# A change to a kernel

A Trainium2 kernel in raw Bass. Each change is traced through the code before it is run; then its result is given, and at the end why.

## The inputs

From the reference program:

~~~python
D_MODEL = 1024
BATCH = 1
SEQ = 512
DEPTH = 2
DEC_BATCH = 8
DEC_SEQ = 8
PAST_LEN = 4096
PAGE_SIZE = 128
H_RET = 4
DK_RET = D_MODEL // 8
DV_RET = D_MODEL // 4
D_RET_QK = H_RET * DK_RET
D_RET_V = H_RET * DV_RET
RET_CHUNK = 128
ROPE_BASE = 10000.0
D_LRU = D_MODEL
N_LRU_BLOCKS = 8
LRU_BLOCK = D_LRU // N_LRU_BLOCKS
CONV_W = 4
RG_C = 8.0
D_FF = 4 * D_MODEL
NORM_EPS = 1e-6
GN_EPS = 1e-5
D_IN = 2 * D_RET_QK + 2 * D_RET_V + 2 * D_LRU + 2 * D_MODEL
kernel_name = 'hybrid_retention_rglru_adaln_step'
_drawn_inputs = setup_inputs
def setup_inputs(seed: int = 0) -> dict:
    key = jax.random.key(seed)
    ks = jax.random.split(key, 32)
    f32 = jnp.float32
    def nrm(k, shape, scale):
        return jax.random.normal(k, shape, f32) * scale
    u = jax.random.uniform(ks[20], (DEPTH, D_LRU), f32, 0.9, 0.999)
    a0 = u ** (1.0 / RG_C)
    lru_lambda = jnp.log(a0) - jnp.log1p(-a0)
    return {
        'x_prompt': nrm(ks[0], (BATCH, SEQ, D_MODEL), 1.0),
        'x_sample': nrm(ks[1], (DEC_BATCH, DEC_SEQ, D_MODEL), 1.0),
        'c_prompt': nrm(ks[2], (BATCH, D_MODEL), 1.0),
        'c_sample': nrm(ks[3], (DEC_BATCH, D_MODEL), 1.0),
        'state_ret': nrm(ks[4], (DEPTH, DEC_BATCH, H_RET, DK_RET, DV_RET), 0.5),
        'state_lru': nrm(ks[5], (DEPTH, DEC_BATCH, D_LRU), 0.5),
        'state_conv': nrm(ks[6], (DEPTH, DEC_BATCH, CONV_W - 1, D_LRU), 1.0),
        'w_ada': nrm(ks[7], (DEPTH, D_MODEL, 6 * D_MODEL), 0.5 * D_MODEL ** -0.5),
        'b_ada': nrm(ks[8], (DEPTH, 6 * D_MODEL), 0.01),
        'norm1_g': 1.0 + nrm(ks[9], (DEPTH, D_MODEL), 0.02),
        'norm2_g': 1.0 + nrm(ks[10], (DEPTH, D_MODEL), 0.02),
        'w_in': nrm(ks[11], (DEPTH, D_MODEL, D_IN), D_MODEL ** -0.5),
        'w_proj_ret': nrm(ks[12], (DEPTH, D_RET_V, D_MODEL), D_RET_V ** -0.5),
        'w_proj_lru': nrm(ks[13], (DEPTH, D_LRU, D_MODEL), D_LRU ** -0.5),
        'w_out': nrm(ks[14], (DEPTH, D_MODEL, D_MODEL), D_MODEL ** -0.5),
        'conv_w': nrm(ks[15], (DEPTH, CONV_W, D_LRU), CONV_W ** -0.5),
        'conv_b': nrm(ks[16], (DEPTH, D_LRU), 0.01),
        'w_rg_a': nrm(ks[17], (DEPTH, N_LRU_BLOCKS, LRU_BLOCK, LRU_BLOCK), LRU_BLOCK ** -0.5),
        'b_rg_a': nrm(ks[18], (DEPTH, D_LRU), 0.01),
        'w_rg_x': nrm(ks[19], (DEPTH, N_LRU_BLOCKS, LRU_BLOCK, LRU_BLOCK), LRU_BLOCK ** -0.5),
        'b_rg_x': nrm(ks[21], (DEPTH, D_LRU), 0.01),
        'lru_lambda': lru_lambda,
        'w_mlp1': nrm(ks[22], (DEPTH, D_MODEL, D_FF), D_MODEL ** -0.5),
        'w_mlp2': nrm(ks[23], (DEPTH, D_FF, D_MODEL), D_FF ** -0.5),
        'final_g': 1.0 + nrm(ks[24], (D_MODEL,), 0.02),
    }
def setup_inputs(seed=0):
    import zlib
    import numpy as np
    out = dict(_drawn_inputs(seed))
    spreads = {}
    factors = {'norm2_g': 4.523, 'b_rg_a': 38.392, 'b_rg_x': 8.0, 'final_g': 8.224}
    for name, (base, spread) in spreads.items():
        noise = np.random.default_rng([zlib.crc32(name.encode()), seed]).standard_normal(out[name].shape)
        drawn = base * np.exp(spread * noise) if base else spread * noise
        out[name] = __import__('jax').numpy.asarray(drawn.astype(out[name].dtype))
    for name, factor in factors.items():
        out[name] = (out[name] * factor).astype(out[name].dtype)
    return out
~~~

## The kernel

This version passes the check below. Parts that the changes do not touch are left out, as marked.

~~~python
from contextlib import ExitStack
import numpy as np
import concourse.bass as bass
from concourse import mybir
F32 = mybir.dt.float32
F32R = mybir.dt.float32r
ALU = mybir.AluOpType
ACT = mybir.ActivationFunctionType
DM, SEQ, DEPTH, DB, DS, PAST = 1024, 512, 2, 8, 8, 4096
HEADS, DK, DV, CHUNK = 4, 128, 256, 128
GELU_CUBE = 0.044715
NORM_EPS, GN_EPS, DEC_W = 1e-6, 1e-5, 4
KT = DM // 128
COLS = 32
HALVES = 64
HALF_P, HALF_S = SEQ // 2, DB * DS // 2
HALF = HALF_P + HALF_S
TOK = 2 * HALF
GROUPS = 1 + DB
ADA_COLS = 6 * DM
ADA_GROUPS = ADA_COLS // 512
ADA_PROLOGUE = 4
ADA_PAIRS = ADA_GROUPS // 2
PAIR = 16
ADA_ORDER = ((0, 1), (0, 0), (0, 2), (0, 4), (0, 3), (0, 5), (1, 1), (1, 0), (1, 2), (1, 4), (1, 3), (1, 5))
# ... lines 26 to 31 stand in the diff
PART = HALF // STRIPS
PAD = DEC_W - 1
STRIP = PAD + SEQ + DB * (PAD + DS)
TAPS = STRIP - PAD
AT_Q, AT_K, AT_V = 0, 4, 8
AT_MA, AT_G, AT_XL, AT_GL, _, AT_MB, AT_LRU, AT_OUT = (16 + 8 * n for n in range(8))
# ... lines 38 to 72 left out
S_BADA, S_G1, S_G2, S_CW, S_CB, S_BA, S_BX, S_LAM, NSMALL = 0, 48, 56, 64, 96, 104, 112, 120, 128
# ... lines 74 to 82 left out
def one(buf, m):
    return buf[:, bass.ds(m, 1), :].rearrange("p o (a b) -> p (o a) b", a=2)
def prompt(tile):
    return tile[:, :, 0:HALF_P]
def sample(tile):
    return tile[:, :, HALF_P:HALF]
def build(nc, stream, ada_in, x_in, c_in, small_in, fg_in, h0_in, conv_in, wrg_in, state_in, const_in,
          y_out, ret_p_out, lru_out, conv_out, ret_s_out):
    ctx = ExitStack()
    with ctx:
        at = [(nc.sbuf_base + 31) // 32 * 32]
        def place(name, shape, dt=F32, offset=None):
            size = int(np.prod(shape[1:])) * 4
            if offset is None:
                offset = at[0]
                at[0] += (size + 31) // 32 * 32
                assert at[0] <= nc.sbuf_usable_end, (name, at[0])
            t = nc.alloc_sbuf_tensor_at(name, shape, dt, offset=offset)
            offs[name] = offset
            return t
        offs = {}
# ... lines 104 to 107 left out
        weight_h = place("weight_h", [128, 4, 1024], F32R)
        weight_l = place("weight_l", [128, 4, 1024], F32R)
        x = place("x", [128, KT, TOK])
        h_hi = place("h_hi", [128, KT, TOK], F32R)
        h_lo = place("h_lo", [128, KT, TOK], F32R)
# ... lines 113 to 116 left out
        o_t = place("o_t", [128, KT, TOK], F32, offs["b_hi"])
        tmp = place("tmp", [128, 8, TOK])
        side = place("side", [128, 2, 672])
        v_tok = place("v_tok", [128, SEQ // 128, DM], F32, offs["tmp"])
        v_s = place("v_s", [128, DM], F32, offs["side"])
        lo = offs["b_lo"]
        ada_raw = [place(f"ada_raw{n}", [128, 1024], F32, offs["mix"] + n * 4096) for n in range(4)]
        ada_row = place("ada_row", [128, 512], F32, offs["mix"] + 4 * 4096)
        two_raw = [place(f"two_raw{n}", [128, 1024], F32, at_byte) for n, at_byte in
# ... lines 126 to 131 stand in the diff
        t3_hi, t3_lo, t2_hi, t2_lo, t4_hi, t4_lo = (
            place(f"t{n}_{part}", [128, 4, HALF], F32R, at_byte) for n, part, at_byte in
            ((3, "hi", offs["qk"]), (3, "lo", offs["qk"] + quad), (2, "hi", offs["qk"] + 2 * quad), (2, "lo", offs["qk"] + 3 * quad),
             (4, "hi", offs["tmp"] + 2 * quad), (4, "lo", offs["tmp"] + 3 * quad)))
        f3, f2, f4 = (place(f"f{n}", [128, 4, HALF], F32, offs[f"t{n}_lo"]) for n in (3, 2, 4))
        g3, g2, g4 = (place(f"g{n}", [128, 4, HALF], F32, offs[f"t{n}_hi"]) for n in (3, 2, 4))
        h_lo_f = place("h_lo_f", [128, KT, TOK], F32, offs["h_lo"])
        on_p = place("on_p", [128, 2, DV], F32, offs["tmp"] + 4 * 4096)
# ... lines 140 to 156 left out
        small = place("small", [128, DEPTH, NSMALL])
# ... lines 158 to 160 left out
        ada = place("ada", [128, 6 * KT, GROUPS])
        ada_sum = place("ada_sum", [128, KT, GROUPS])
        scale1 = place("scale1", [128, KT, GROUPS])
# ... lines 164 to 177 left out
        def cst(name, rows=128):
# ... lines 179 to 191 left out
        misc = ctx.enter_context(nc.psum_tensor("misc", [128, 4, 512], F32))
# ... lines 193 to 195 left out
        h_split, l_split, tile_done, acc_free = sem("h_split"), sem("l_split"), sem("tile_done"), sem("acc_free")
        small_loaded, const_loaded = sem("small_loaded"), sem("const_loaded")
        params_loaded, setup_act, setup_dve = sem("params_loaded"), sem("setup_act"), sem("setup_dve")
        c_loaded = sem("c_loaded")
        x_loaded, tables_loaded, act_squares = sem("x_loaded"), sem("tables_loaded"), sem("act_squares")
        tap_ready = sem("tap_ready")
        ada_loaded = [sem(f"ada_loaded{n}") for n in range(4)]
        first_loaded = [ada_loaded] + [[sem(f"first_loaded{g}_{n}") for n in range(4)] for g in range(1, ADA_PROLOGUE + 1)]
        two_loaded = [sem(f"two_loaded{n}") for n in range(4)]
        ada_used, ada_copied = sem("ada_used"), sem("ada_copied")
        ada_turned, ada_out_ready, ada_ready, scales_ready = sem("ada_turned"), sem("ada_out_ready"), sem("ada_ready"), sem("scales_ready")
        squares_ready, square_chain, mean_ready, std_ready = sem("squares_ready"), sem("square_chain"), sem("mean_ready"), sem("std_ready")
        rstd_ready, xn_ready, h_rounded, h_ready = sem("rstd_ready"), sem("xn_ready"), sem("h_rounded"), sem("h_ready")
# ... lines 209 to 229 left out
        first_samples = sem("first_samples")
        bias_chain = sem("bias_chain")
        half_done, x_last, last_chain = sem("half_done"), sem("x_last"), sem("last_chain")
        y_done, y_rest, stored, waited = sem("y_done"), sem("y_rest"), sem("stored"), sem("waited")
# ... lines 234 to 239 left out
        scaled, s_scaled, spread, spread_kept = sem("scaled"), sem("s_scaled"), sem("spread"), sem("spread_kept")
# ... lines 241 to 250 left out
        spread_p, spread_s = misc[:, 0:2, 0:HALF_P], misc[:, 0:2, HALF_P:HALF]
        def samples(tile):
            return tile[:].rearrange("p k (a c) -> p k a c", a=2)[:, :, :, HALF_P:HALF]
        def part_s(part):
            return h_s[:, :, part, :].rearrange("p k (a c) -> p k a c", a=2)
        def by_sample(tile):
            return samples(tile).rearrange("p k a (b t) -> p k a b t", t=DS)
        def to_samples(rows):
            return rows[:, :, 1:GROUPS].rearrange("p k (a b) -> p k a b", a=2).unsqueeze(4).to_broadcast([128, KT, 2, DB // 2, DS])
# ... lines 260 to 267 left out
        def rounded(n):
            return n * 9 + 1
        def column(tile, m):
            return tile[:, m:m + 1, 0:1].rearrange("p o a -> p (o a)")
# ... lines 272 to 277 left out
        def unit_source(u):
            first, second = unit_blocks(u)
# ... lines 280 to 288 left out
        def _(sp):
            def load(t, slot):
                sp.dma_start(raw[:, slot, :], stream[bass.ds(t, 1)].rearrange("o p n -> (o p) n")).then_inc(raw_loaded[slot], 16)
            def load_range(lay, first, count):
                with sp.Fori(0, count // 4) as i:
                    for j in range(4):
                        sp.wait_ge(l_split, lay * LAYER_TILES + i * 4 + (first + j + 1))
                        load(lay * RAW_TILES + i * 4 + (first + j + 4), j)
            def load_ada(n, before):
                for j in range(4):
                    sp.wait_ge(ada_used, before * 4 + j + 1)
                    sp.dma_start(ada_raw[j][:], ada_in[n * 4 + j]).then_inc(ada_loaded[j], 16)
            def load_into(n, slots, loaded):
                for j in range(4):
                    sp.dma_start(slots[j][:], ada_in[n * 4 + j]).then_inc(loaded[j], 16)
            def load_step(lay, t):
                sp.wait_ge(l_split, lay * LAYER_TILES + (t + 1))
# ... lines 306 to 313 stand in the diff
            for dst, src in [(fg[:], fg_in), (lru_c[:], h0_in), (conv_c[:], conv_in)]:
                sp.dma_start(dst, src).then_inc(params_loaded, 16)
            for t in range(2):
                sp.dma_start(wrg[:, t, :], wrg_in[t]).then_inc(wrg_loaded[t], 16)
            for lay in range(DEPTH):
# ... lines 319 to 330 left out
                sp.wait_ge(m_split, lay * KT + KT)
# ... lines 332 to 336 left out
                for qt in range(QUARTERS):
                    for t in range(16):
                        if qt and t < 8:
                            sp.wait_ge(unit_low, fast_round(lay, qt) * UNITS + (3, 6, 10, 14)[t // 2])
                        else:
                            sp.wait_ge(l_split, lay * LAYER_TILES + (AT_MLP + t if qt == 0 else second_tile(qt) + t - 8) + 1)
# ... lines 343 to 346 left out
                        if lay == 0 and qt == QUARTERS - 1 and t == 7:
                            sp.dma_start(tables[:], const_in[:, NFIRST:NCONST]).then_inc(tables_loaded, 16)
                        if lay == 0 and qt == QUARTERS - 1 and t == 10:
                            load_into(ADA_JOINT[2] + 2, first_raw[4], first_loaded[4])
                            load_into(ADA_JOINT[2] + 3, first_raw[3], first_loaded[3])
                            load_into(ADA_JOINT[2] + 1, two_raw, two_loaded)
                            load_ada(ADA_JOINT[2], ADA_JOINT[2] - 1)
            for h, m in ((0, 0), (0, 2), (0, 4), (1, 2), (1, 6)):
                if h or m < 4:
                    sp.wait_ge(y_done, 3 + m + 2 if h else min(m + 2, 3))
                if not h and m:
                    sp.wait_ge(y_rest, m - 1)
                sp.dma_start(y_out[:, h, m:m + 2, :], y_half[:, h, m:m + 2, :]).then_inc(stored, 16)
        @block.scalar
        def _(act):
            A = nc.scalar.activation
            for one_more in start_at_1["act"]:
                act.sem_inc(one_more, 1)
# ... lines 365 to 371 stand in the diff
            c_raw, c_sig, c_silu = (tmp[:, n, 0:KT * GROUPS] for n in range(3))
            A(c_sig, c_raw, ACT.Sigmoid).then_inc(setup_act, 1)
            act.wait_ge(small_loaded, 16)
            lam = small[:, :, S_LAM:S_LAM + KT]
            e_abs, e_neg = tmp[:, 3, 0:16].rearrange("p (l k) -> p l k", l=2), tmp[:, 4, 0:16]
            A(e_abs, lam, ACT.Abs).then_inc(setup_act, 1)
            act.wait_ge(setup_act, 2)
            A(e_neg, tmp[:, 3, 0:16], ACT.Exp, scale=-1.0).then_inc(setup_act, 1)
            def split_h(lay, off, i, j):
                act.wait_ge(tile_done, lay * LAYER_TILES + i * 4 + (off + j + 1))
                act.wait_ge(raw_loaded[(j + 2) % 4], lay * (RAW_TILES * 4) + i * 16 + 16 * (off // 4 + (j + 2) // 4 + 1))
                A(weight_h[:, j % 2, :], raw[:, (j + 2) % 4, :], ACT.Copy).then_inc(h_split, 1)
            def copied(lay, off, i, j):
                act.wait_ge(acc_free, lay * LAYER_TILES + i * 4 + (off + j + 3))
            def ada_row_out(p):
                act.wait_ge(ada_used, p * 8 + 8)
                if p and p - 1 not in ADA_SUMMED:
                    act.wait_ge(ada_ready, p + 2)
                A(ada_row[:], misc[:, 2 + p % 2, :], ACT.Copy).then_inc(ada_copied, 1)
            def ada_sum_out(p):
                act.wait_ge(ada_turned, p + 1)
                act.wait_ge(ada_ready, p + 2)
# ... lines 394 to 397 left out
                A(ada_sum[:].rearrange("p (g q) c -> p g q c", g=2), pair[:, :, :, 0:GROUPS], ACT.Copy).then_inc(ada_out_ready, 1)
# ... lines 399 to 401 left out
            def norm_std(n):
                act.wait_ge(mean_ready, n + 1)
                A(std, misc[:, 0, 0:HALF], ACT.Sqrt, bias=eps_n[:]).then_inc(std_ready, 1)
            def scale_tile(m, scale):
                A(prompt(one(tmp, m)), prompt(one(x, m)), ACT.Identity, scale=column(scale, m)).then_inc(scaled, 1)
            def load_root_table():
# ... lines 408 to 418 stand in the diff
                scale_tile(KT - 1, scale)
                norm_std(n)
                ada_row_out(group // 2)
                ada_sum_out(group // 2)
                act.wait_ge(ada_ready, NORM_SHIFT[n] + 2)
                if n == 2:
                    act.wait_ge(ada_used, (group + 3) * 4)
                high(n, shift_at)
                ada_row_out(group // 2 + 1)
            for lay in range(DEPTH):
                if lay == 0:
                    act.wait_ge(x_loaded, 16)
                    for m in range(0, KT, 2):
                        A(qk[:, m, :], x[:, m, :], ACT.Square).then_inc(act_squares, 1)
                    act.wait_ge(c_cleared, 1)
                    load_root_table()
# ... lines 435 to 448 stand in the diff
                    if lay == 1 and t == 2:
                        ada_sum_out(ADA_JOINT[2] // 2 + 1)
                    if lay == 0 and 2 <= t < 10:
                        p = (ADA_PROLOGUE + (t - 2) // 2) // 2
                        if t % 4 == 0:
                            ada_row_out(p)
                        elif t % 4 == 1:
                            ada_sum_out(p)
                for t in range(AT_V):
# ... lines 458 to 464 stand in the diff
                    if j % 4 == 3:
                        for c in range(4):
                            act.wait_ge(v_done, lay * 8 + j - 3 + c + 1)
# ... lines 468 to 482 left out
                for t in range(8):
# ... lines 484 to 492 left out
                    A(one(mix, zero + t), one(mix, zero + t), ACT.Sigmoid).then_inc(ma_ready, 1)
                    act.wait_ge(mv_ready, n + 1)
                    A(gstd[:], mv[:, :, 1], ACT.Sqrt, bias=eps_g[:]).then_inc(gstd_ready, 1)
# ... lines 496 to 499 left out
                def round_gated(m):
                    act.wait_ge(g_gated, lay * 8 + m + 1)
                    A(one(b_hi, m), one(tmp, m), ACT.Copy).then_inc(g_rounded, 1)
                for i in range(2):
                    for j in range(4):
# ... lines 505 to 513 left out
                        A(one(tmp, zero + m), acc[j % 2][:, :, 0:HALF], ACT.Sigmoid).then_inc(g_sig, 1)
# ... lines 515 to 517 left out
                        if j % 2 == 0:
                            act.wait_ge(s_mv_ready, n + 1)
                            A(gstd[:, 0:1], mv[:, 0, 1:2], ACT.Sqrt, bias=eps_g[:]).then_inc(s_gstd_ready, 1)
# ... lines 521 to 528 left out
                for m in range(KT):
                    n, a, strip = lay * 8 + m, acc[m % 2][:, :, 0:HALF], side[:, m % 2, 0:STRIP]
                    act.wait_ge(tile_done, lay * LAYER_TILES + (AT_XL + m + 1))
# ... lines 532 to 540 left out
                    A(taps[:, 0:TAPS], strip[:, 0:TAPS], ACT.Identity, scale=small[:, lay, S_CW + m:S_CW + m + 1],
                      bias=small[:, lay, S_CB + m:S_CB + m + 1]).then_inc(tap_ready, 1)
                    if m < 2:
                        round_gated(6 + m)
                def gate_tanh(m):
                    lm, slot = lay * 8 + m, m % 2
# ... lines 547 to 790 left out
            def keep_spread():
                act.wait_ge(spread, 2 * DEPTH + 1)
# ... lines 793 to 800 left out
            for h, m, ready, count in ((1, 0, y_done, 5), (0, 6, y_rest, 5), (1, 4, y_done, 9)):
                act.wait_ge(ready, count)
# ... lines 803 to 809 left out
        def _(dve):
# ... lines 811 to 821 left out
            V.tensor_tensor(c_act[:, :, PAIR:PAIR + GROUPS], c_raw, c_sig, ALU.mult).then_inc(setup_dve, 1)
# ... lines 823 to 842 left out
            dve.wait_ge(x_loaded, 16)
# ... lines 844 to 846 left out
            def first_split(t):
                dve.wait_ge(raw_loaded[t], 16)
                V.tensor_copy(weight_h[:, t, :], raw[:, t, :]).then_inc(h_split, 1)
                dve.wait_ge(h_split, t + 1)
                V.tensor_tensor(weight_l[:, t, :], raw[:, t, :], weight_h[:, t, :].bitcast(F32), ALU.subtract).then_inc(l_split, 1)
            def split_l(lay, off, i, j):
                dve.wait_ge(h_split, lay * LAYER_TILES + i * 4 + (off + j + 3))
                V.tensor_tensor(weight_l[:, j % 2, :], raw[:, (j + 2) % 4, :], weight_h[:, j % 2, :].bitcast(F32), ALU.subtract).then_inc(l_split, 1)
            def done(lay, off, i, j):
                dve.wait_ge(tile_done, lay * LAYER_TILES + i * 4 + (off + j + 1))
            def copied(lay, off, i, j):
                dve.wait_ge(acc_free, lay * LAYER_TILES + i * 4 + (off + j + 3))
            def root(n):
                dve.wait_ge(std_ready, n + 1)
                V.reciprocal(rstd, std).then_inc(rstd_ready, 1)
# ... lines 862 to 877 stand in the diff
                    V.scalar_tensor_tensor(prompt(one(h_lo, m)), prompt(one(tmp, m)), column(ada, m + shift_at), prompt(one(h_hi, m)).bitcast(F32),
# ... lines 879 to 899 stand in the diff
                def gains(lay, scale, seg, g_at):
                    gb = small[:, bass.ds(lay, 1), g_at:g_at + KT].rearrange("p o k -> p (o k)").unsqueeze(2).to_broadcast([128, KT, GROUPS])
                    V.scalar_tensor_tensor(scale[:], ada[:, seg * KT:(seg + 1) * KT, :], 1.0, gb, ALU.add, ALU.mult).then_inc(scales_ready, 1)
                if lay == 0:
# ... lines 904 to 913 stand in the diff
                    norm(2, scale1, 0)
                    dve.wait_ge(tables_loaded, 32)
                for off, factor in ((AT_Q, 1.0), (AT_K, DK ** -0.5)):
                    for j in range(4):
# ... lines 918 to 928 left out
                for j in range(8):
                    if j % 4 == 3:
                        half = j // 4
                        v_half = v_s[0:NB_S, half * 512:half * 512 + 512]
                        done(lay, AT_V, 0, j)
                        V.tensor_copy(v_half, misc[NB_S:2 * NB_S, half, :]).then_inc(v_odd, 1)
                        dve.wait_ge(v_odd, lay * 2 + half + 1)
                        V.tensor_tensor(v_half, misc[0:NB_S, half, :], v_half, ALU.add).then_inc(v_ready, 1)
                        cols = slice(half * 512, half * 512 + 512)
                        dve.wait_ge(v_ready, lay * 2 + half + 1)
                        V.tensor_copy(v_s_hi[:, cols], v_half).then_inc(sample_rounded, 1)
                        dve.wait_ge(sample_rounded, lay * 6 + half + 1)
                        V.tensor_tensor(v_s_lo[:, cols], v_half, v_s_hi[:, cols].bitcast(F32), ALU.subtract).then_inc(sample_split, 1)
                    split_l(lay, AT_V, 0, j)
                for i in range(2):
                    for c in range(4):
# ... lines 945 to 952 left out
                        V.tensor_copy(one(mix, i * 4 + c), acc[c % 2][:, :, 0:HALF]).then_inc(acc_free, 1)
# ... lines 954 to 971 left out
                def split_gated(m):
                    dve.wait_ge(g_rounded, lay * 8 + m + 1)
                    V.tensor_tensor(one(o_lo, m), one(tmp, m), one(b_hi, m).bitcast(F32), ALU.subtract).then_inc(o_split, 1)
# ... lines 975 to 1055 left out
                def scans(m):
# ... lines 1057 to 1063 left out
                    first = lambda b: sample(b).rearrange("p a (b t) -> p a b t", t=DS)[:, :, :, 0]
# ... lines 1065 to 1258 left out
                for qt in range(QUARTERS):
                    if qt == 0:
                        with dve.Fori(0, 2) as i:
                            for j in range(4):
# ... lines 1263 to 1267 left out
                                V.tensor_tensor(one(b_lo, m), tmp[:, 2 + j % 2, :].rearrange("p (a b) -> p a b", a=2), one(b_hi, m).bitcast(F32), ALU.subtract).then_inc(u_split, 1)
                    else:
                        fast_low(qt)
                    if qt == QUARTERS - 1 and lay == 0:
                        dve.wait_ge(ada_ready, ADA_ORDER.index((1, 1)) + 1 + 2)
                        gains(lay + 1, scale1, 1, S_G1)
                    dve.wait_ge(ada_ready, ADA_ORDER.index((lay, 5)) + 1 + 2)
# ... lines 1275 to 1285 left out
            def last_add(h):
# ... lines 1287 to 1290 left out
                else:
                    dve.wait_ge(tile_done, DEPTH * LAYER_TILES)
# ... lines 1293 to 1303 left out
            def last_product(h, m):
                if h:
                    dve.wait_ge(spread, 2 * DEPTH + 2)
                else:
                    dve.wait_ge(spread_kept, 1)
                dve.wait_ge(scaled, 2 * DEPTH * KT + (m + 1 if m < KT - 1 else KT + h))
                V.tensor_tensor(strips_of_half(y_half[:, h, m, :]), strips_of_half(tmp[:, m, half_cols(h)]), misc[:, :, h * PART:(h + 1) * PART], ALU.mult).then_inc(y_done, 1)
# ... lines 1311 to 1319 left out
        def _(pool):
            G = nc.gpsimd
            def sum_squares(wait, chain, between=None):
                for m in range(KT - 1):
                    if m == 5 and between is not None:
                        between()
                    wait(m)
                    if m == 0:
                        G.tensor_tensor(qk[:, 0, :], x[:, m, :], x[:, m, :], ALU.mult).then_inc(square_chain, 1)
                        continue
                    G.tensor_tensor(qk[:, 1, :], x[:, m, :], x[:, m, :], ALU.mult).then_inc(square_chain, 1)
                    pool.wait_ge(square_chain, chain + m * 2)
                    G.tensor_tensor(qk[:, 0, :], qk[:, 0, :], qk[:, 1, :], ALU.add).then_inc(square_chain, 1)
                    pool.wait_ge(square_chain, chain + m * 2 + 1)
                pool.sem_inc(squares_ready, 1)
            def add_bias(p):
                at_layer, seg = ADA_ORDER[p]
# ... lines 1337 to 1342 stand in the diff
                by_feature = lambda t: t.rearrange("p (g q) c -> p g q c", g=2)
                turned = ada_row[:].rearrange("p (q s g c) -> p s g q c", q=4, s=4, g=2)
                done = sum(3 for before in range(p) if before not in ADA_SUMMED)
                G.tensor_tensor(by_feature(dst), turned[:, 0, :, :, 0:GROUPS], by_feature(bias), ALU.add).then_inc(bias_chain, 1)
                for strip in range(1, 4):
                    pool.wait_ge(bias_chain, done + strip)
                    G.tensor_tensor(by_feature(dst), by_feature(dst), turned[:, strip, :, :, 0:GROUPS], ALU.add).then_inc(bias_chain if strip < 3 else ada_ready, 1)
            pool.sem_inc(ada_ready, 2)
# ... lines 1351 to 1353 left out
            for lay in range(DEPTH):
# ... lines 1355 to 1362 left out
                for i in range(2):
                    for c in range(4):
# ... lines 1365 to 1367 left out
                        cols = slice((c // 2) * HALF + (c % 2) * CHUNK, (c // 2) * HALF + (c % 2) * CHUNK + CHUNK)
# ... lines 1369 to 1384 left out
                def gate_head(h):
                    pool.wait_ge(s_o_t_ready, lay * 4 + h + 1 + 1)
                    for m in (2 * h, 2 * h + 1):
                        pool.wait_ge(acc_free, lay * LAYER_TILES + (AT_G + m + 3))
                        G.tensor_tensor(one(tmp, m), one(tmp, m), one(o_t, m), ALU.mult).then_inc(g_gated, 1)
# ... lines 1390 to 1398 left out
                for qt in range(QUARTERS):
                    for j in range(8 if qt == 0 else 0):
                        pool.wait_ge(acc_free, lay * LAYER_TILES + (AT_MLP + j + 3))
                        G.tensor_tensor(tmp[:, 2 + j % 2, :], tmp[:, j % 2, :], tmp[:, j % 2, :], ALU.mult).then_inc(u_ready, 1)
# ... lines 1403 to 1411 left out
            pool.wait_ge(scaled, 2 * DEPTH * KT + KT)
            for m in range(3, KT):
                G.tensor_tensor(y_half[:, 0, m, :], tmp[:, m, half_cols(0)], qk[:, 3, half_cols(0)], ALU.mult).then_inc(y_rest, 1)
        @block.tensor
        def _(pe):
# ... lines 1417 to 1419 left out
            def stream_tile(lay, off, i, j, rhs_hi, rhs_lo, ready=None, order=range(KT)):
# ... lines 1421 to 1437 left out
                last.then_inc(tile_done, 1)
# ... lines 1439 to 1444 left out
            def mean_square(n):
                pe.wait_ge(squares_ready, n + 1)
                for h in range(2):
                    rows, cols = strips_of(h)
                    M(misc[rows, 0, 0:HALF], mean_w[:, 0:HALVES], qk[:, 0, cols], start=True, stop=False)
                pe.wait_ge(act_squares, KT // 2 + n)
                for h in range(2):
                    rows, cols = strips_of(h)
                    last = M(misc[rows, 0, 0:HALF], mean_w[:, 0:HALVES], qk[:, 1, cols], start=False, stop=True)
                last.then_inc(mean_ready, 1)
            def spread_root(n):
                pe.wait_ge(rstd_ready, n + 1)
                for h in range(2):
                    rows, _ = strips_of(h)
                    last = M(misc[:, h, 0:HALF], pick[rows, :], rstd[rows, :], start=True, stop=True)
                last.then_inc(spread, 1)
            def first_mean():
                pe.wait_ge(squares_ready, 1)
                pe.wait_ge(act_squares, KT // 2)
                for m in range(KT):
                    for h in range(2):
                        rows, cols = strips_of(h)
                        last = M(misc[rows, 0, 0:HALF], mean_w[:, 0:HALVES], qk[:, m, cols], start=(m == 0), stop=(m == KT - 1))
                last.then_inc(mean_ready, 1)
# ... lines 1469 to 1490 stand in the diff
                on_low(0)
                on_high(1, KT // 2)
# ... lines 1493 to 1499 stand in the diff
                    for j in range(4):
                        pe.wait_ge(loaded[j], loads * 16 + 16)
                        for kk in range(2):
                            k = 2 * j + kk
                            cols = slice(COLS * (k % 4), COLS * (k % 4 + 1))
# ... lines 1505 to 1511 stand in the diff
                    pe.wait_ge(const_loaded, 16)
                    for q in range(4):
                        if p not in ADA_SUMMED:
                            last = nc.tensor.transpose(misc[:, 2 + p % 2, q * 128:(q + 1) * 128], ada_row[:, q * 128:(q + 1) * 128], ident)
                            continue
                        last = M(misc[:, 2 + p % 2, q * 96:(q + 1) * 96], ada_row[:, q * 128:(q + 1) * 128], strips, start=True, stop=True)
                    last.then_inc(ada_turned, 1)
                def joint(which):
                    n, before = ADA_JOINT[which], {1: 5, 2: 10, 3: 11}[which]
                    def spread_and_turn():
                        spread_root(which)
                        turn(n // 2)
                    ada_group(n, before)
                    mean_square(which)
                    ada_group(n + 1, which - 1, two_raw, two_loaded)
                    third, fourth = (1, 2) if which % 2 else (4, 3)
                    loads = which // 2 + 1 if which % 2 else 0
# ... lines 1529 to 1541 stand in the diff
                    if lay == 1 and t == 2:
                        turn(ADA_JOINT[2] // 2 + 1)
                    if lay == 0 and 2 <= t < 10:
                        n = ADA_PROLOGUE + (t - 2) // 2
                        if t % 2 == 0:
                            ada_group(n, n - ADA_PROLOGUE + 1)
                        elif t % 4 == 1:
                            turn(n // 2)
                first_pair(lay, AT_Q, 2 * lay)
                for t in range(2, AT_V):
                    stream_tile(lay, AT_Q, 0, t, h_hi, h_lo)
                    ada_between(t)
                def v_chunk(j, c):
                    first, last_k = j % 4 == 0, j % 4 == 3
                    cols = slice((c // 2) * HALF + (c % 2) * CHUNK, (c // 2) * HALF + (c % 2) * CHUNK + CHUNK)
# ... lines 1557 to 1567 left out
                def v_samples(j):
                    first, last_k, k = j % 4 == 0, j % 4 == 3, 2 * (j % 4)
# ... lines 1570 to 1577 left out
                for j in range(8):
# ... lines 1579 to 1587 left out
                    last.then_inc(tile_done, 1)
# ... lines 1589 to 1635 left out
                def sample_updates(n, first, v_cols):
                    pe.wait_ge(sample_split, lay * 6 + 2 + n % 4 + 1)
                    for q in range(2):
                        for c, (kd, v) in enumerate(((kd_hi, v_s_hi), (kd_hi, v_s_lo), (kd_lo, v_s_hi))):
                            for half in range(2):
                                rows = slice(COLS * half, COLS * (half + 1))
# ... lines 1642 to 1772 left out
            def last_spread(h):
                pe.wait_ge(rstd_ready, 2 * DEPTH + h + 1)
                for q in range(STRIPS):
                    rows = slice(COLS * q, COLS * (q + 1))
                    last = M(misc[:, q, h * PART:(h + 1) * PART], pick[rows, :], last_rstd(h)[rows, :], start=True, stop=True)
                last.then_inc(spread, 1)
# ... lines 1779 to 1783 left out
            last_half(1, KT // 2, KT // 2).then_inc(tile_done, 1)
# ... lines 1785 to 1787 left out
def constants():
# ... lines 1789 to 1793 left out
    half = DK // 2
# ... lines 1795 to 1831 left out
def behind_prompt(a):
    return np.ascontiguousarray(np.concatenate([np.zeros_like(a[:, :, :1]), a], axis=2))
def kernel(**inputs):
# ... lines 1835 to 1838 left out
    for l in range(DEPTH):
        z = a["w_in"][l]
        cut = lambda lo, hi: tiles(z[:, lo:hi])
        w += [cut(0, 1024), token_major(z[:, 1024:2048]), cut(5120, 6144), cut(2048, 3072), cut(3072, 4096), np.stack([cut(4096, 5120), tiles(a["w_proj_ret"][l])], axis=1).reshape(-1, 128, 1024),
              cut(6144, 7168), tiles(a["w_proj_lru"][l]), tiles(a["w_out"][l])]
        w1, w2 = tiles(a["w_mlp1"][l]), a["w_mlp2"][l]
        for q in range(QUARTERS):
# ... lines 1846 to 1852 stand in the diff
    small = np.concatenate([
        a["b_ada"].reshape(DEPTH, 48, 128), a["norm1_g"].reshape(DEPTH, KT, 128), a["norm2_g"].reshape(DEPTH, KT, 128),
        a["conv_w"].reshape(DEPTH, DEC_W * KT, 128)] + [a[n].reshape(DEPTH, KT, 128) for n in ("conv_b", "b_rg_a", "b_rg_x", "lru_lambda")], axis=1)
    w_rg = np.concatenate([a["w_rg_a"], a["w_rg_x"]], axis=3).reshape(DEPTH * KT, 128, 256)
    arrays = {
        "stream": stream,
        "ada_in": w_ada,
        "x_in": np.ascontiguousarray(np.concatenate([xp, xs], axis=3).reshape(128, KT, TOK)),
        "c_in": np.ascontiguousarray(per_feature(np.concatenate([a["c_prompt"], a["c_sample"]])).reshape(128, KT * GROUPS)),
        "small_in": np.ascontiguousarray(small.transpose(2, 0, 1)),
# ... lines 1863 to 1865 left out
        "wrg_in": np.concatenate([w_rg, w_rg[:2]]),
# ... lines 1867 to 1879 left out
    rows = lambda t: t.transpose(2, 3, 1, 0).reshape(-1, DM)
# ... lines 1881 to 1885 left out
~~~

## The check

Each version is built for the chip and then run in the instruction-level simulator with its race detector on. The run must end, and the outputs must be finite and agree with the reference within bounds. A version can fail by a data race, a semaphore race, a deadlock, NaN or inf, wrong values, a read of memory that it has not written, or a refusal by the build. The simulator fills memory that was never written with NaN and refuses most reads of bytes that still belong to an earlier tile.

## Change 1, to the kernel above

~~~diff
--- before.py
+++ after.py
@@ -26,6 +26,7 @@
 ADA_JOINT = {1: 8, 2: 16, 3: 20}
 ADA_MLP = 12
 ADA_SUMMED = (0, 1, 4, 10)
+GAINS_A, SCALED_A, HIGH_A, SUM_A, HIGH_B = range(1, 6)
 NORM_SHIFT = [ADA_ORDER.index(pair) + 1 for pair in ((0, 0), (0, 3), (1, 0), (1, 3))]
 NB_S = DB * DS
 STRIPS = 4
@@ -126,6 +127,8 @@
                    enumerate([offs["qk"] + 2 * TOK * 4 + q * 4096 for q in range(3)] + [offs["side"]])]
         first_raw = [ada_raw] + [[place(f"first_raw{g}_{q}", [128, 1024], F32, offs[home] + q * 4096) for q in range(4)]
                                  for g, home in ((1, "b_hi"), (2, "b_lo"), (3, "h_lo"), (4, "h_hi"))]
+        early_raw = first_raw[0:3] + [[place(f"early_raw{q}", [128, 1024], F32, offs[home] + slot * 4096)
+                                       for q, (home, slot) in enumerate((("weight_h", 2), ("weight_h", 3), ("weight_l", 2), ("weight_l", 3)))]]
         x_part = place("x_part", [128, 2, NB_S], F32, offs["side"] + 4608)
         kept_sums = place("kept_sums", [128, 2, 2, HALF], F32, offs["side"])
         quad = 4 * HALF * 4
@@ -306,8 +309,9 @@
                 if t >= AT_V:
                     sp.wait_ge(tile_done, lay * LAYER_TILES + (t + 1))
                 load(lay * RAW_TILES + (t + 4), t % 4)
+            sp.dma_start(x[:], x_in).then_inc(x_loaded, 16)
             for n in range(ADA_PROLOGUE):
-                load_into(n, first_raw[n], first_loaded[n])
+                load_into(n, early_raw[n], first_loaded[n])
             for t in (2, 3):
                 load(t, t)
             sp.dma_start(tables[:], const_in[:, NFIRST:NCONST]).then_inc(tables_loaded, 16)
@@ -365,7 +369,6 @@
             act.dma_start(tmp[:, 0, 0:KT * GROUPS], c_in).then_inc(c_loaded, 16)
             act.dma_start(small[:], small_in).then_inc(small_loaded, 16)
             act.dma_start(const[:], const_in[:, 0:NFIRST]).then_inc(const_loaded, 16)
-            act.dma_start(x[:], x_in).then_inc(x_loaded, 16)
             for t in range(2):
                 act.dma_start(raw[:, t, :], stream[t]).then_inc(raw_loaded[t], 16)
             act.wait_ge(c_loaded, 16)
@@ -408,11 +411,23 @@
                 A(gstd[:, 0:1], eps_n[:], ACT.Sqrt)
             def high(n, shift_at):
                 for m in range(KT):
-                    act.wait_ge(xn_ready, n * 9 + (m + 2 if n and m else m + 1))
+                    act.wait_ge(xn_ready, n * 9 + (m + 2 if m else 1))
                     A(prompt(one(h_hi, m)), prompt(one(tmp, m)), ACT.Identity, bias=column(ada, m + shift_at)).then_inc(h_rounded, 1)
-                    if m == 0 and n:
+                    if m == 0:
                         act.wait_ge(xn_ready, n * 9 + 2)
                         A(samples(h_hi), samples(tmp), ACT.Copy).then_inc(h_rounded, 1)
+            def first_high(half):
+                act.wait_ge(ada_ready, half + 1 + 2)
+                if half:
+                    act.wait_ge(scales_ready, 1)
+                else:
+                    act.wait_ge(first_samples, GAINS_A)
+                for m in range(4 * half, 4 * half + 4):
+                    act.wait_ge(xn_ready, m + 1)
+                    A(prompt(one(h_hi, m)), prompt(one(tmp, m)), ACT.Identity, bias=column(ada, m), scale=column(scale1, m)).then_inc(h_rounded, 1)
+                for m in range(4 * half, 4 * half + 4):
+                    act.wait_ge(h_rounded, m + 1)
+                    A(prompt(one(tmp, m)), prompt(one(tmp, m)), ACT.Identity, bias=column(ada, m), scale=column(scale1, m)).then_inc(scaled, 1)
             def joint(n, scale, shift_at):
                 group = ADA_JOINT[n]
                 square_last(n)
@@ -435,14 +450,10 @@
                     norm_std(0)
                     ada_row_out(0)
                     ada_sum_out(0)
-                    act.wait_ge(scales_ready, 1)
-                    for m in range(KT):
-                        if m == 6:
-                            ada_row_out(1)
-                        scale_tile(m, scale1)
+                    first_high(0)
+                    ada_row_out(1)
                     ada_sum_out(1)
-                    act.wait_ge(ada_ready, 2 + 2)
-                    high(0, 0)
+                    first_high(1)
                 else:
                     joint(2, scale1, 0)
                 def ada_between(t):
@@ -458,7 +469,7 @@
                     split_h(lay, AT_Q, 0, t)
                     ada_between(t)
                     if t == 2:
-                        act.wait_ge(h_ready, lay * 2 * 9 + 1)
+                        act.wait_ge(h_ready, lay * 2 * 9 + (1 if lay else 9))
                         A(part_s(0), samples(h_hi), ACT.Copy)
                         A(part_s(1), samples(h_lo), ACT.Copy).then_inc(h_s_ready, 1)
                 for j in range(8):
@@ -862,16 +873,9 @@
             def scale_samples(n, source, scale):
                 V.tensor_tensor(by_sample(tmp), by_sample(source), to_samples(scale), ALU.mult).then_inc(s_scaled, 1)
             def shift_samples(n, shift_at):
-                if n == 0:
-                    V.tensor_tensor(by_sample(h_hi), by_sample(tmp), to_samples(ada[:, shift_at:shift_at + KT, :]), ALU.add).then_inc(first_samples, 1)
-                    dve.wait_ge(first_samples, 1)
                 V.tensor_tensor(by_sample(tmp), by_sample(tmp), to_samples(ada[:, shift_at:shift_at + KT, :]), ALU.add).then_inc(xn_ready, 1)
             def low(n, shift_at):
-                if n == 0:
-                    dve.wait_ge(first_samples, 1)
-                    dve.wait_ge(xn_ready, 9)
-                else:
-                    dve.wait_ge(h_rounded, rounded(n))
+                dve.wait_ge(h_rounded, rounded(n))
                 V.tensor_tensor(samples(h_lo), samples(tmp), samples(h_hi).bitcast(F32), ALU.subtract).then_inc(h_ready, 1)
                 for m in range(KT):
                     dve.wait_ge(h_rounded, rounded(n) + m)
@@ -879,21 +883,59 @@
                                            ALU.add, ALU.subtract).then_inc(h_ready, 1)
             def norm(n, scale, shift_at):
                 scale_samples(n, x, scale)
-                if n:
-                    root(n)
+                root(n)
                 dve.wait_ge(s_scaled, 2 * n + 1)
                 dve.wait_ge(spread, n + 1)
                 V.tensor_tensor(samples(tmp), samples(tmp), spread_s.unsqueeze(1).to_broadcast([128, KT, 2, HALF_S]), ALU.mult).then_inc(s_scaled, 1)
                 for m in range(KT):
                     dve.wait_ge(scaled, n * KT + m + 1)
                     V.tensor_tensor(prompt(one(tmp, m)), prompt(one(tmp, m)), spread_p, ALU.mult).then_inc(xn_ready, 1)
-                    if m == (0 if n else KT - 1):
+                    if m == 0:
                         dve.wait_ge(s_scaled, 2 * n + 2)
                         dve.wait_ge(ada_ready, NORM_SHIFT[n] + 2)
                         shift_samples(n, shift_at)
                 if n % 2 == 0:
-                    dve.wait_ge(ada_used, (ADA_JOINT[n] if n else 0) * 4 + 16)
+                    dve.wait_ge(ada_used, ADA_JOINT[n] * 4 + 16)
                 low(n, shift_at)
+            def first_norm():
+                def feature_half(tile, half):
+                    return tile[:, 4 * half:4 * half + 4]
+                def scale_and_shift(half):
+                    cols = lambda tile: by_sample(tile)[:, 4 * half:4 * half + 4]
+                    of_half = lambda rows: to_samples(rows)[:, 4 * half:4 * half + 4]
+                    rows = slice(4 * half, 4 * half + 4)
+                    gb = small[:, 0:1, S_G1 + 4 * half:S_G1 + 4 * half + 4].rearrange("p o k -> p (o k)").unsqueeze(2).to_broadcast([128, 4, GROUPS])
+                    dve.wait_ge(ada_ready, half + 1 + 2)
+                    gains_done, scaled_done = ((first_samples, GAINS_A), (first_samples, SCALED_A)) if half == 0 else ((scales_ready, 1), (s_scaled, 2))
+                    V.scalar_tensor_tensor(scale1[:, rows, :], ada[:, KT + 4 * half:KT + 4 * half + 4, :], 1.0, gb, ALU.add, ALU.mult).then_inc(gains_done[0], 1)
+                    dve.wait_ge(*gains_done)
+                    dve.wait_ge(s_scaled, 1)
+                    V.tensor_tensor(cols(tmp), cols(tmp), of_half(scale1), ALU.mult).then_inc(scaled_done[0], 1)
+                    dve.wait_ge(*scaled_done)
+                    high_at = (HIGH_A, HIGH_B)[half]
+                    V.tensor_tensor(cols(h_hi), cols(tmp), of_half(ada[:, 0:KT, :]), ALU.add).then_inc(first_samples, 1)
+                    dve.wait_ge(first_samples, high_at)
+                    sum_done = ((first_samples, SUM_A), (xn_ready, 9))[half]
+                    V.tensor_tensor(cols(tmp), cols(tmp), of_half(ada[:, 0:KT, :]), ALU.add).then_inc(sum_done[0], 1)
+                    dve.wait_ge(*sum_done)
+                    last = V.tensor_tensor(samples(h_lo)[:, rows], samples(tmp)[:, rows], samples(h_hi)[:, rows].bitcast(F32), ALU.subtract)
+                    if half == 0:
+                        last.then_inc(h_ready, 1)
+                def normal(half):
+                    for m in range(4 * half, 4 * half + 4):
+                        V.tensor_tensor(prompt(one(tmp, m)), prompt(one(x, m)), spread_p, ALU.mult).then_inc(xn_ready, 1)
+                def first_low(half):
+                    for m in range(4 * half, 4 * half + 4):
+                        dve.wait_ge(scaled, m + 1)
+                        V.tensor_tensor(prompt(one(h_lo, m)), prompt(one(tmp, m)), prompt(one(h_hi, m)).bitcast(F32), ALU.subtract).then_inc(h_ready, 1)
+                dve.wait_ge(spread, 1)
+                V.tensor_tensor(samples(tmp), samples(x), spread_s.unsqueeze(1).to_broadcast([128, KT, 2, HALF_S]), ALU.mult).then_inc(s_scaled, 1)
+                normal(0)
+                scale_and_shift(0)
+                normal(1)
+                first_low(0)
+                scale_and_shift(1)
+                first_low(1)
             for lay in range(DEPTH):
                 dve.wait_ge(x_mlp, lay * 32 + 1)
                 carry(dve)
@@ -904,10 +946,7 @@
                     first_split(0)
                     first_split(1)
                     root(0)
-                    dve.wait_ge(ada_ready, 1 + 2)
-                    gains(lay, scale1, 1, S_G1)
-                    dve.wait_ge(scales_ready, 1)
-                    norm(0, scale1, 0)
+                    first_norm()
                     dve.wait_ge(tables_loaded, 16)
                     dve.wait_ge(params_loaded, 16 * 3)
                 else:
@@ -1337,6 +1376,11 @@
                 pool.wait_ge(ada_out_ready, p + 1)
                 bias = small[:, bass.ds(at_layer, 1), seg * KT:(seg + 1) * KT].rearrange("p o q -> p (o q)").unsqueeze(2).to_broadcast([128, KT, GROUPS])
                 dst = ada[:, seg * KT:(seg + 1) * KT, :]
+                if p < 2:
+                    at_half = lambda t: t.rearrange("p (s h q) c -> p s h q c", s=2, h=2)[:, :, p, :, :]
+                    both = small[:, 0:1, 0:2 * KT].rearrange("p o q -> p (o q)").unsqueeze(2).to_broadcast([128, 2 * KT, GROUPS])
+                    G.tensor_tensor(at_half(ada[:, 0:2 * KT, :]), ada_sum[:].rearrange("p (s q) c -> p s q c", s=2), at_half(both), ALU.add).then_inc(ada_ready, 1)
+                    return
                 if p in ADA_SUMMED:
                     G.tensor_tensor(dst, ada_sum[:], bias, ALU.add).then_inc(ada_ready, 1)
                     return
@@ -1469,22 +1513,35 @@
             def first_pair(lay, off, n):
                 pe.wait_ge(l_split, lay * LAYER_TILES + off + 2)
                 pe.wait_ge(acc_free, lay * LAYER_TILES + off + 2)
-                def on_high(j, first):
-                    for k in range(first, first + KT // 2):
+                def on_high(j, first, count=KT // 2):
+                    for k in range(first, first + count):
                         if j == 0:
                             pe.wait_ge(h_rounded, rounded(n) + k)
-                        if n == 0 and k == 0:
-                            pe.wait_ge(first_samples, 1)
+                        if n == 0 and j == 0 and k % 4 == 0:
+                            pe.wait_ge(first_samples, (HIGH_A, HIGH_B)[k // 4])
                         for w in (weight_h, weight_l):
                             for half in range(2):
                                 M(acc[j][:, half, 0:HALF], w[:, j, k * 128:(k + 1) * 128], h_hi[:, k, half * HALF:(half + 1) * HALF], start=(k == 0 and w is weight_h), stop=False)
-                def on_low(j):
-                    for k in range(KT):
+                def on_low(j, steps=range(KT)):
+                    for k in steps:
                         if j == 0:
                             pe.wait_ge(h_ready, n * 9 + k + 2)
                         for half in range(2):
                             last = M(acc[j][:, half, 0:HALF], weight_h[:, j, k * 128:(k + 1) * 128], h_lo[:, k, half * HALF:(half + 1) * HALF], start=False, stop=(k == KT - 1))
-                    last.then_inc(tile_done, 1)
+                    if k == KT - 1:
+                        last.then_inc(tile_done, 1)
+                if n == 0:
+                    on_high(0, 0)
+                    ada_group(3, 0, early_raw[3], first_loaded[3], lambda: on_high(1, 0), 0)
+                    on_low(0, range(4))
+                    turn(1)
+                    on_low(1, range(4))
+                    on_high(0, 4)
+                    on_high(1, 4, 2)
+                    on_low(0, range(4, KT))
+                    on_high(1, 6, 2)
+                    on_low(1, range(4, KT))
+                    return
                 on_high(0, 0)
                 on_high(0, KT // 2)
                 on_high(1, 0)
@@ -1493,7 +1550,7 @@
                 on_low(1)
             pe.wait_ge(setup_dve, 1)
             for lay in range(DEPTH):
-                def ada_group(n, loads, slots=ada_raw, loaded=ada_loaded, between=None):
+                def ada_group(n, loads, slots=ada_raw, loaded=ada_loaded, between=None, after=1):
                     p, odd = n // 2, n % 2
                     pe.wait_ge(ada_ready, p + 1)
                     at_col = 0 if odd else PAIR
@@ -1505,7 +1562,7 @@
                             last = M(misc[cols, 2 + p % 2, :], c_act[:, k, at_col:at_col + COLS], slots[j][:, kk * 512:(kk + 1) * 512],
                                      start=(odd == 0 and k < 4), stop=(odd == 1 and k >= 4))
                         last.then_inc(ada_used, 1)
-                        if j == 1 and between is not None:
+                        if j == after and between is not None:
                             between()
                 def turn(p):
                     pe.wait_ge(ada_copied, p + 1)
@@ -1529,13 +1586,11 @@
                     ada_group(n + 2, loads, first_raw[third], first_loaded[third], spread_and_turn)
                     ada_group(n + 3, max(loads, 1), first_raw[fourth], first_loaded[fourth])
                 if lay == 0:
-                    ada_group(0, 0, first_raw[0], first_loaded[0])
-                    ada_group(1, 0, first_raw[1], first_loaded[1], first_mean)
+                    ada_group(0, 0, first_raw[0], first_loaded[0], first_mean)
+                    ada_group(1, 0, first_raw[1], first_loaded[1])
+                    spread_root(0)
                     turn(0)
-                    spread_root(0)
                     ada_group(2, 0, first_raw[2], first_loaded[2])
-                    ada_group(3, 0, first_raw[3], first_loaded[3])
-                    turn(1)
                 else:
                     joint(2)
                 def ada_between(t):
@@ -1846,7 +1901,8 @@
             w += [w1[q * 8:(q + 1) * 8], tiles(w2[q * 1024:(q + 1) * 1024])]
     w.append(w[0][:STREAM - DEPTH * RAW_TILES])
     w_ada = [ada_tiles(a["w_ada"][l]).reshape(ADA_PAIRS, -1, 128, 1024) for l in range(DEPTH)]
-    w_ada = np.concatenate([w_ada[l][seg] for l, seg in ADA_ORDER])
+    by_half = [w_ada[0][seg][4 * half:4 * half + 4] for half in range(2) for seg in range(2)]
+    w_ada = np.concatenate(by_half + [w_ada[l][seg] for l, seg in ADA_ORDER[2:]])
     stream = np.concatenate(w)
     xp = per_feature(a["x_prompt"][0]).reshape(128, KT, 2, HALF_P)
     xs = per_feature(a["x_sample"].reshape(NB_S, DM)).reshape(128, KT, 2, HALF_S)
~~~

### Trace

1. Diff inventory.
- Constants: `GAINS_A..HIGH_B` = 1..5, thresholds on `first_samples`.
- `early_raw`: groups 0-2 keep their buffers; group 3 moves from `h_lo` to slots 2, 3 of `weight_h` and `weight_l`.
- SP: `x` now loads from this queue, ahead of the ada groups; ACT loses that DMA.
- ACT: `high` keeps its n>0 form; new `first_high`; `ada_row_out(1)` and `ada_sum_out(1)` move; the sample copy in layer 0 waits for `h_ready` 9.
- DVE: the n=0 branches go; new `first_norm`.
- Pool: `add_bias` for p<2 writes half of segments 0 and 1.
- PE: `first_pair` gets an n==0 order holding `ada_group(3)` and `turn(1)`; `first_mean` moves into group 0; `spread_root(0)` precedes `turn(0)`.
- Host: the first 16 tiles of `w_ada` are reordered.

2. Do the host order and the Pool add agree? Each segment has 8 tiles, two groups of 4. `by_half` gives group 0 = seg 0 half 0, group 1 = seg 1 half 0, group 2 = seg 0 half 1, group 3 = seg 1 half 1. `ada_sum_out` stores "(g q)", so g is the segment. Pool reads it as "(s q)" and writes `(s h q)[:, :, p]`: rows 0-3 and 8-11 for p=0, 4-7 and 12-15 for p=1. The bias is `small[:, 0:1, 0:16]` with S_BADA = 0, split the same way. Shapes are [128,2,4,9] on all three operands, all in SBUF. Values agree.

3. Buffer of group 3. A slot is 1024*4 = 4096 bytes, so slots 2 and 3 lie inside each 16384-byte tensor. `first_split` writes slots 0 and 1, `split_h` and `split_l` write `j % 2`. SP writes the buffer, signals `first_loaded[3]`, and `ada_group(3, 0, early_raw[3], ...)` waits `loaded[j]` for 16. Next question: the removed DVE wait `ada_used >= 16` guarded group 3 in `h_lo`. Prologue groups now occupy mix, b_hi, b_lo and the weight slots, so the early `h_lo` write destroys nothing. The later `first_raw[3]` load still comes second on its semaphore, so its count stands.

4. DVE counts in `first_norm`. The product with `spread_s` makes `s_scaled` 1. `normal(0)` makes `xn_ready` 1-4. Half 0: gains -> `first_samples` 1, scaled -> 2, `h_hi` -> 3 = HIGH_A, sum -> 4 = SUM_A, `h_lo` -> `h_ready` 1. `normal(1)` makes `xn_ready` 5-8. `first_low(0)` makes `h_ready` 2-5. Half 1: `scales_ready` 1, `s_scaled` 2, `first_samples` 5 = HIGH_B, `xn_ready` 9. `first_low(1)` makes `h_ready` 6-9. Totals 9, 9, 2, 1 equal the old ones, so n=1 bases hold. Each same-engine read after write among the samples has a wait between, as the Trainium skill asks for DVE.

5. ACT counts. `first_high` adds 4+4 to `h_rounded` and 4+4 to `scaled`; the old code gave 8 and 8. For n=1, m=0 makes 9 and the samples 10 = `rounded(1)`. Values: `h_hi` is rounded from `scale1*tmp + ada`; the second pass writes the full sum over `tmp` after `act.wait_ge(h_rounded, m + 1)`; DVE subtracts after `scaled >= m + 1`. For m=5 these are h_rounded 6 and scaled 6. Prompt and sample columns (0-255 and 256-287 of each half) are disjoint.

6. Deadlock? PE: group 0 with `first_mean` after j=1, needing x, now first on SP. Group 1, then `spread_root(0)` needs `rstd_ready` from DVE, which needs `std_ready` from ACT's `norm_std(0)`, which needs only `mean_ready`. `turn(0)` needs `ada_copied` 1, from `ada_used` 8: issued. Group 2. `on_high(0, 0)` needs `h_rounded` 1-4 and `first_samples` 3, both from `ada_ready` 3. Group 3 brings `ada_used` to 16. `on_low(0, range(4))` needs `h_ready` 2-5, from `scaled` 1-4, before any half-1 work that needs `ada_ready` 4. `turn(1)` needs `ada_copied` 2, which ACT gives after `first_high(0)`. `on_high(0, 4)` then needs `ada_ready` 4, from `ada_sum_out(1)` and Pool. No cycle.

7. PE accumulation. For j=0: start at k=0 with `weight_h`, then k 0-3, lows 0-3, highs 4-7, lows 4-7 with stop at k=7. Tile 1 has highs 0-3, lows 0-3, highs 4-5, 6-7, lows 4-7. Each product occurs once and each acc half is its own accumulation; group 3 lies in misc bank 3. `tile_done` goes 1 then 2. After 1, ACT may overwrite weight slot 0; `on_high(1, 6, 2)` reads slot 1. Nothing stale is read.

8. Half-B samples of `h_lo` carry no increment. `on_low` at k=4 waits `h_ready` 6, from a later DVE instruction. ACT and DVE queues are strict FIFO; the per-instruction drain makes the next op wait. `part_s(0)` and `part_s(1)` show the same form of signalling, and ACT's sample copy waits for 9, so half B of both operands is covered.

9. Pool writes `ada` half 1, others read half 0. Even the bounding range, rows 4-15, meets only the gains read of rows 8-11. That read is complete, since ACT's `first_high(0)` waits `first_samples` 1 before `ada_sum_out(1)`. The shift reads are rows 0-3.

10. Banks 0 and 1: `spread_root(0)` rewrites bank 0 after `rstd_ready`, hence after ACT's Sqrt read. DVE reads them through `normal(1)`, which precedes `h_ready` 2, awaited by PE before any V tile. `turn(1)` overwrites bank 3 only after `ada_copied` 2. `tmp` scratch of the c and lambda setup: DVE's first `tmp` write in `first_norm` follows `spread` 1, which follows ACT's Sqrt, behind its scratch work.

11. Moved wait: `pe.wait_ge(const_loaded, 16)` sits in `turn`, which used to precede `spread_root(0)`. Now `pick` is read first. Is `pick` part of `const`? Its definition is left out. `first_mean` already read `mean_w` before that wait in the passing order, so at least that matrix is filled by, or ordered through, another path. Whether `pick` shares it cannot be seen in the printed lines, and the verdict cannot rest on it.

12. Operand forms: the sliced `by_sample` and `to_samples` keep the old dimensions with 4 in place of 8; `prompt(x) * spread_p` has one PSUM input. `feature_half` is unused.

13. Weighing. No printed line yields a fault. The riskiest new access is PE's read of `h_hi` for k=4-7, closed by `first_samples` HIGH_B plus `h_rounded`; the unseen source of `pick` is the residual doubt, and would be a data race. The forecast is that the version passes.

Verdict before the run: it passes the check (chance of passing: 69 in 100).

### Result

The version failed with a data race.

~~~text
RaceCondition: Single-core race (core 0)
READ(const_126) without proper synchronization with prior op WRITE(const_126) that updates const_loaded to 16, but this READ only waited on const_loaded >= 0. The prior op is SDMA packets on HWDGE queue of Activation (qActDynamicHW) engines 0,1,2,3,4,5,6,7,8,9,10,11,12,13,14,15 (#2 on engine 0).
Prior Instruction I-819 : ACT DMACopy out=[dt.float32@const_126_set:[[480, 128], [1, 480]]] in=[dt.float32@const_in_set:[[2972, 128], [1, 480]]] queue=qActDynamicHW mode=Copy oob_is_err=True cce_op=AluOpType.bypass single_packet=False ant_dge_precooked=True  update:S[const_loaded]+=16
Current Instruction I-8023 :  PE Matmult wait:S[act_squares]>=4 out=[dt.float32@misc_set:[[2048, 64], [1, 288]]] in=[dt.float32@qk_59_set:[[4608, 128], [1, 288]], dt.float32@const_126_set+128:[[480, 128], [1, 64]]] start_tensor_calc=True stop_tensor_calc=False tile_size=(128, 64) tile_position=(0, 0) 
~~~

## Why change 1 failed

Another version passed the same check. Against the failing version:

~~~diff
--- before.py
+++ after.py
@@ -1503,6 +1503,7 @@
                     last = M(misc[:, h, 0:HALF], pick[rows, :], rstd[rows, :], start=True, stop=True)
                 last.then_inc(spread, 1)
             def first_mean():
+                pe.wait_ge(const_loaded, 16)
                 pe.wait_ge(squares_ready, 1)
                 pe.wait_ge(act_squares, KT // 2)
                 for m in range(KT):
~~~

In the version before the change the Activation queue carried `c_in`, `small_in`, `const[:]` and then `x[:]`. `first_mean` waits only for `squares_ready` and `act_squares`, and the squares follow `x_loaded`. That was enough for `mean_w`. The Trainium skill (DMA: Bandwidth & Descriptors) states that each engine consumes a ring in order, and that its semaphore write lands only after that engine's earlier writes. With 128 partitions both DMAs use all 16 engines, so `x_loaded` at 16 implied that `const` had landed.

The change issues `x` with `sp.dma_start(x[:], x_in)`, on another ring. `x_loaded` at 16 then no longer implies that `const` has landed. PE reaches `first_mean` inside `ada_group(0)`. Its only printed `const_loaded` wait is in `turn`, which comes later. The message names this pair: I-819 writes `const_126`, and I-8023, waiting for `act_squares>=4`, reads 64 columns of it, with only "const_loaded >= 0" behind it.

The repair puts `pe.wait_ge(const_loaded, 16)` first in `first_mean`. It cures the race, and it also covers the `pick` read of `spread_root(0)`, which follows on PE. The rule comes from the message and that page. On a chip, by that page, an engine's semaphore write also follows its earlier writes from other queues, but nothing makes an engine process the `const` descriptors of one ring before the `x` descriptors of the other, so stale weights are possible, though `const` is issued early. Not run on a chip.

The trace in hindsight. Step 11 reached the place and closed it wrongly. It says `mean_w` is "filled by, or ordered through, another path", because the passing order read it before the wait in `turn`. That path was never named. It was the Activation queue: the removed line `act.dma_start(x[:], x_in).then_inc(x_loaded, 16)` stood after the `const` load. Step 1 had noted that ACT lost this DMA, and step 6 used the move only for deadlock. Asking what `x_loaded` had implied about earlier DMAs on its queue would have shown the loss, since `first_mean` prints no wait for `const_loaded`.

Step 11 then laid the doubt on `pick`. If `pick` is a part of `const`, as is likely, the repair's wait covers it.

Step 8 leans on the DVE drain for visibility, which the Trainium skill's VectorE page says it does not give; the sound part is the increment of a later instruction. The passing version keeps those lines, and the simulator accepted them.

To carry over. When a DMA moves to another issuing queue, list every read that relied on its semaphore to cover DMAs issued earlier on the old queue, and check that each such reader is still ordered after the load of the data it reads, for example by a wait on that load's semaphore.
